# A change to a kernel

A Trainium2 kernel in raw Bass. Each change is traced through the code before it is run; then its result is given, and at the end why.

## The inputs

From the reference program:

~~~python
D_MODEL = 1024
BATCH = 1
SEQ = 512
DEPTH = 1
SSM_HEADS = 16
SSM_HEAD_DIM = 64
SSM_WIDTH = SSM_HEADS * SSM_HEAD_DIM
SSM_GROUPS = 2
SSM_STATE = 128
CONV_WIDTH = 4
CHUNK = 128
CONV_DIM = SSM_WIDTH + 2 * SSM_GROUPS * SSM_STATE
ATT_HEADS = 16
ATT_HEAD_DIM = 64
ATT_WIDTH = ATT_HEADS * ATT_HEAD_DIM
Q_BLOCK = 128
MIX_WIDTH = SSM_WIDTH + ATT_WIDTH
D_FF = 4 * D_MODEL
SPLITS = [SSM_WIDTH,
          SSM_WIDTH + CONV_DIM,
          SSM_WIDTH + CONV_DIM + SSM_HEADS,
          SSM_WIDTH + CONV_DIM + SSM_HEADS + ATT_WIDTH,
          SSM_WIDTH + CONV_DIM + SSM_HEADS + 2 * ATT_WIDTH,
          SSM_WIDTH + CONV_DIM + SSM_HEADS + 3 * ATT_WIDTH]
IN_COLS = SPLITS[-1] + ATT_HEADS
DEEPNORM_ALPHA = (2.0 * DEPTH) ** 0.25
DEEPNORM_BETA = (8.0 * DEPTH) ** -0.25
LN_EPS = 1e-5
RMS_EPS = 1e-5
HEAD_DIM = 64
N_Q_HEADS = 8
N_KV_HEADS = 2
Q_REP = N_Q_HEADS // N_KV_HEADS
ATTN_WIDTH = N_Q_HEADS * HEAD_DIM
KV_WIDTH = N_KV_HEADS * HEAD_DIM
WINDOW = 128
def setup_inputs(seed=0):
    out = dict(first_inputs(seed))
    for name, value in second_inputs(seed + 1).items():
        if name != "x":
            out[name + "_2"] = value
    return out
def setup_inputs(seed=0):
    import zlib
    import numpy as np
    out = dict(_drawn_inputs(seed))
    spreads = {}
    factors = {'conv_b': 6.241,
     'ln1_b': 2.981,
     'ln2_b': 3.117,
     'b_in_2': 3.012,
     'sinks_2': 50.595,
     'ln_v_g_2': 5.92,
     'ln_v_b_2': 25.869,
     'b_spatial_2': 4.199,
     'b_router_2': 3.664,
     'b_gate_2': 8.0,
     'b_up_2': 8.0,
     'b_down_2': 6.376,
     'ln2_b_2': 2.851,
     'b_out_2': 2.905}
    for name, (base, spread) in spreads.items():
        noise = np.random.default_rng([zlib.crc32(name.encode()), seed]).standard_normal(out[name].shape)
        drawn = base * np.exp(spread * noise) if base else spread * noise
        out[name] = __import__('jax').numpy.asarray(drawn.astype(out[name].dtype))
    for name, factor in factors.items():
        out[name] = (out[name] * factor).astype(out[name].dtype)
    return out
~~~

## The kernel

This version passes the check below. Parts that the changes do not touch are left out, as marked.

~~~python
from contextlib import ExitStack
import concourse.bass as bass
from concourse import mybir
F32 = mybir.dt.float32
BF16 = mybir.dt.bfloat16
I32 = mybir.dt.int32
U32 = mybir.dt.uint32
ALU = mybir.AluOpType
ACT = mybir.ActivationFunctionType
AX_X = mybir.AxisListType.X
P = 128
D = 1024
S = 512
T = S // P
KB = D // P
HALF = 512
# ... lines 17 to 30 left out
EXPERTS = 32
# ... lines 32 to 35 left out
TOP_K = 4
CAP = 64
MAX_SLOTS = S * TOP_K // CAP + EXPERTS - 1
LIST = MAX_SLOTS + 1
MOST = S // CAP
SLOT = 4096
RING = 4
# ... lines 43 to 77 left out
class Weights:
    def __init__(self, nc, ctx, A):
        self.plan = plan_weights(A)
        self.index = {c[0]: n for n, c in enumerate(self.plan)}
        self.ring = ctx.enter_context(nc.sbuf_tensor("weight_ring", [P, RING * SLOT], F32))
# ... lines 83 to 88 left out
        self.final = count
# ... lines 90 to 93 left out
        at = (n % RING) * SLOT
# ... lines 95 to 98 left out
    def load(self, sp, keys):
        for key in keys:
# ... lines 101 to 104 left out
            for off, size, src in self.plan[n][2]:
                dst = self.ring[:, at + off:at + off + size].rearrange("p (k n) -> p k n", n=src.shape[-1])
                sp.dma_start(dst, src).then_inc(self.landed[n % RING], 16)
    def upto(self, sp, stop):
# ... lines 109 to 112 left out
def chain(eng, sem):
    count = [0]
    def step(ins):
        count[0] += 1
        ins.then_inc(sem, 1)
        eng.wait_ge(sem, count[0])
    return step
def bc_mid(ap, n):
    return ap.unsqueeze(1).to_broadcast([ap.shape[0], n, ap.shape[-1]])
def bc_last(ap, n):
    return ap.unsqueeze(2).to_broadcast([ap.shape[0], ap.shape[-1], n])
# ... lines 124 to 126 left out
def stage_prepare(nc, A, G):
    with ExitStack() as ctx:
        def sb(name, shape, dt=F32):
            return ctx.enter_context(nc.sbuf_tensor(name, shape, dt))
        sem = G.sem
# ... lines 132 to 143 left out
        ps = G.ps
# ... lines 145 to 154 left out
        def _(pool):
            nc.gpsimd.memset(G.ident[:], 0.0).then_inc(consts, 1)
# ... lines 157 to 168 left out
            keep(G.ident, ALU.not_equal, 0, -1, 1, 1.0).then_inc(ident_ok, 1)
# ... lines 170 to 218 left out
        def _(pe):
            pe.wait_ge(c_in, 16)
            pe.wait_ge(ident_ok, 8)
            nc.tensor.transpose(ps[:, 3, 0:KB], c_rows[:], G.ident[0:KB, 0:KB]).then_inc(c_done, 1)
# ... lines 223 to 230 left out
            for k in range(KB):
# ... lines 232 to 238 left out
                if k == 3:
                    pe.wait_ge(params_in, 16 * 11)
                    nc.tensor.transpose(ps[:, 0, 0:R_ALL], prow[:], G.ident[0:R_ALL, 0:R_ALL]).then_inc(pcol_t, 1)
# ... lines 242 to 271 left out
def stage_streams(nc, A, G):
    with ExitStack() as ctx:
        def sb(name, shape, dt=F32):
            return ctx.enter_context(nc.sbuf_tensor(name, shape, dt))
        sem = G.sem
        ps = G.ps
# ... lines 278 to 288 left out
        rows = sb("sum_rows", [48, S])
# ... lines 290 to 303 left out
        def _(sp):
            G.W.upto(sp, G.W.index[("qkv", 0)] + RING)
            sp.wait_ge(rows_ok, 2)
            sp.dma_start(G.sums_dram[0:16, :], rows[0:16, :]).then_inc(G.sums_out, 16)
            sp.dma_start(G.sums_dram[16:32, :], rows[32:48, :]).then_inc(G.sums_out, 16)
        @block.gpsimd
        def _(pool):
# ... lines 311 to 314 left out
            for m, c0 in ((0, 2 * D), (1, 5 * D)):
                pool.dma_start(bg[:, m, :], A["b_ada"][0:1, c0:c0 + D].to_broadcast([P, D])).then_inc(G.gate_bias_in, 16)
# ... lines 317 to 415 left out
        def _(dve):
# ... lines 417 to 436 left out
            nc.vector.tensor_tensor(G.av[:], v[:], bc_mid(mul[:], T), ALU.mult).then_inc(av_ok, 1)
            def sums():
                dve.wait_ge(sums_done, 1)
                nc.vector.tensor_copy(rows[0:16, :], ps[0:16, 7, :]).then_inc(rows_ok, 1)
                nc.vector.tensor_scalar(rows[32:48, :], ps[32:48, 7, :], -1.0, None, ALU.mult).then_inc(rows_ok, 1)
# ... lines 442 to 468 left out
def stage_mixer(nc, A, G):
# ... lines 470 to 473 left out
    with ExitStack() as ctx:
        def sb(name, shape, dt=F32):
            return ctx.enter_context(nc.sbuf_tensor(name, shape, dt))
        sem = G.sem
        ps = G.ps
# ... lines 479 to 723 left out
        def _(dve):
# ... lines 725 to 756 left out
            def ssm_in(n):
# ... lines 758 to 763 left out
                nc.vector.tensor_tensor(xc[:], ps[:, B_X, :].rearrange("p (h w) -> p h w", w=HEAD),
                                        bc_last(G.dt[:, c, 8 * g:8 * g + 8], HEAD), ALU.mult).then_inc(q["xc_ready"], 1)
# ... lines 766 to 824 left out
class Norm:
    def __init__(self, nc, ctx, G, name, gain, shift):
        def sem(x):
            return G.sem(f"{name}_{x}")
        self.nc, self.G, self.gain, self.shift = nc, G, gain, shift
        self.u_ok, self.var_ok, self.root_ok = sem("u_ok"), sem("var_ok"), sem("root_ok")
        self.normed, self.step, self.gain_in = sem("normed"), sem("step"), sem("gain_in")
# ... lines 832 to 835 left out
        self.chain = None
    def load(self, eng):
        eng.dma_start(self.gb[:, 0, :], self.gain.to_broadcast([P, D])).then_inc(self.gain_in, 16)
        eng.dma_start(self.gb[:, 1, :], self.shift.to_broadcast([P, D])).then_inc(self.gain_in, 16)
    def moments(self, dve, t):
        nc, X = self.nc, self.G.X
# ... lines 842 to 852 left out
        nc, X = self.nc, self.G.X
# ... lines 854 to 858 left out
        nc, X = self.nc, self.G.X
# ... lines 860 to 865 left out
def stage_out(nc, A, G):
    with ExitStack() as ctx:
        def sb(name, shape, dt=F32):
            return ctx.enter_context(nc.sbuf_tensor(name, shape, dt))
        sem = G.sem
        ps = G.ps
# ... lines 872 to 953 left out
        def _(dve):
# ... lines 955 to 1002 left out
            for k in range(4, KB):
                nc.vector.tensor_scalar(G.hT[:, k, (T - 1) * P:], ps[:, TURN[T - 1][1], (k % 4) * P:(k % 4 + 1) * P],
# ... lines 1005 to 1039 left out
def stage_ffn(nc, A, G):
    with ExitStack() as ctx:
        def sb(name, shape, dt=F32):
            return ctx.enter_context(nc.sbuf_tensor(name, shape, dt))
        sem = G.sem
        ps = G.ps
# ... lines 1046 to 1052 left out
        summed = sem("ffn_summed")
        turned, h_ok = sem("turned2"), sem("x2T_ok")
        zeros, zeros_ok = sb("zeros", [P, D]), sem("zeros_ok")
# ... lines 1056 to 1059 left out
        def x_operand(f, name):
# ... lines 1061 to 1063 left out
            return x_quarter(aT if f % 2 else G.hT)(i, j)
# ... lines 1065 to 1072 left out
        def kept(name):
            return products[:, seven.ORDER.index(name)]
        def out_rows(t, h):
            return kept((("P2", "P3"), ("P4", "P5"))[t // 2][h])[:, t % 2, :]
        def bank(f, name, j):
            b = ps[:, seven.BANKS[name] + j, :]
            return b if f % 2 else b.rearrange("p (k n) -> p k n", k=2)
        @block.sync
# ... lines 1081 to 1095 stand in the diff
                    act.wait_ge(seven.done, seven.product(2 * g, "P1", j))
                    nc.scalar.copy(result("C21", j), bank(2 * g, "P1", j)).then_inc(seven.p1_kept, 1)
                for name in seven.ORDER if g == 0 else ():
                    for j in range(2):
                        act.wait_ge(seven.done, seven.product(1, name, j))
                        nc.scalar.copy(kept(name)[:, j, :], bank(1, name, j)).then_inc(seven.kept_act, 1)
            def copy_x(t):
                act.wait_ge(turned, t + 1)
                for half in range(2 if t < T - 1 else 1):
                    nc.scalar.copy(G.hT[:, 4 * half:4 * half + 4, t * P:(t + 1) * P],
# ... lines 1106 to 1115 left out
        def _(pe):
# ... lines 1117 to 1146 left out
            def seven_products(f):
                for name in seven.ORDER:
                    operands_ready(f, name)
                    x, y = x_operand(f, seven.X_OF[name]), y_operand(f, seven.Y_OF[name])
                    for j in range(2):
                        bank_ready(f, name, j)
                        out = bank(f, name, j)
# ... lines 1154 to 1198 left out
        def _(dve):
            def join(g, n, out, a, name, j):
                dve.wait_ge(seven.done, seven.product(2 * g, name, j))
                nc.vector.tensor_tensor(out, a, bank(2 * g, name, j), ALU.add).then_inc(seven.joined, 1)
# ... lines 1203 to 1243 left out
            def down(g):
                f = 2 * g + 1
                y = lambda name: y_operand(f, name)
                def keep(*names):
                    for name in names if g else ():
                        for j in range(2):
                            rows = kept(name)[:, j, :]
                            dve.wait_ge(seven.done, seven.product(f, name, j))
                            seven.wait_kept(dve, g - 1, name, j)
                            nc.vector.tensor_tensor(rows, rows, bank(f, name, j), ALU.add).then_inc(seven.kept_dve, 1)
# ... lines 1254 to 1259 left out
            def down_rows():
                seven.wait_kept(dve, FG - 2, "P4", 1)
                for n, (out, a) in enumerate((("P2", "P1"), ("P6", "P1"), ("P7", "P6"), ("P6", "P5"), ("P4", "P7"),
# ... lines 1263 to 1265 left out
                    nc.vector.tensor_tensor(kept(out), kept(out), kept(a), ALU.add).then_inc(rows_joined, 1)
# ... lines 1267 to 1283 left out
            for t in range(T):
                x, mv = G.X[:, t, :], ln.mv
                for h in range(2):
# ... lines 1287 to 1292 left out
                    nc.vector.scalar_tensor_tensor(out=x[:, at], in0=x[:, at], scalar=ALPHA, in1=out_rows(t, h),
                                                   op0=ALU.mult, op1=ALU.add).then_inc(summed, 1)
                    dve.wait_ge(summed, 2 * t + h + 1)
# ... lines 1296 to 1306 left out
            nc.vector.tensor_copy(G.hT[:, 4:8, (T - 1) * P:], ps[:, 3, :].rearrange("p (k n) -> p k n", n=P)).then_inc(h_ok, 1)
def stage_second(nc, A, G):
    NB = 2 * T
    with ExitStack() as ctx:
        def sb(name, shape, dt=F32):
            return ctx.enter_context(nc.sbuf_tensor(name, shape, dt))
        sem = G.sem
        ps = G.ps
# ... lines 1315 to 1343 left out
        def _(sp):
# ... lines 1345 to 1351 left out
            for dst, src in w:
                sp.dma_start(dst, src).then_inc(q["params"], 16)
# ... lines 1354 to 1356 left out
            sp.dma_start(G.b_router[:], A["b_router_2"][0:1, :].to_broadcast([P, EXPERTS])).then_inc(G.router_in, 16)
# ... lines 1358 to 1362 left out
        def _(pool):
            nc.gpsimd.iota(iota_i[:], pattern=[[1, P]], base=0, channel_multiplier=0).then_inc(q["iota_ok"], 1)
            nc.gpsimd.iota(tok_i[:], pattern=[[P, T]], base=0, channel_multiplier=1).then_inc(q["iota_ok"], 1)
# ... lines 1366 to 1372 left out
            for n in range(NB):
# ... lines 1374 to 1378 left out
                if n == NB - 2:
                    pool.wait_ge(q["gn_mid"], 1)
                    for i, op in ((0, ALU.mult), (1, ALU.add)):
                        nc.gpsimd.tensor_tensor(g[:], g[:], bc_mid(lnr[:, i, :], T), op).then_inc(q["gn_ok"], 1)
# ... lines 1383 to 1431 left out
        def _(pe):
# ... lines 1433 to 1506 left out
            def spatial_turned():
# ... lines 1508 to 1510 left out
                nc.tensor.transpose(ps[:, 7, 0:8], bsp_rows[:], G.ident[0:8, 0:8]).then_inc(q["wt_done"], 1)
# ... lines 1512 to 1584 left out
        def _(dve):
# ... lines 1586 to 1632 left out
            def spatial_weights():
                dve.wait_ge(q["wt_done"], 1)
                for h in range(2):
                    nc.vector.tensor_tensor(wspT[:, 4 * h:4 * h + 4, :], ps[:, 4 + h, :].rearrange("p (g n) -> p g n", n=P),
                                            bc_mid(G.tri[:], 4), ALU.mult).then_inc(q["wt_ok"], 1)
# ... lines 1638 to 1649 left out
            def gate_scaled():
                dve.wait_ge(q["groot_ok"], 1)
                step(nc.vector.reciprocal(gs[:, 3, :], gs[:, 2, :]))
                nc.vector.tensor_tensor(g3, g3, bc_last(gs[:, 3, :], HEAD), ALU.mult).then_inc(q["gn_mid"], 1)
# ... lines 1654 to 1689 left out
            tail = chain(dve, ln.step)
            def finish(t):
                dve.wait_ge(q["y_done"], t + 1)
                x, mv = G.X[:, t, :], ln.mv
                x2 = x.rearrange("p (h n) -> p h n", h=2)
                nc.vector.tensor_tensor(x2, x2, ps[:, 2 * (t % 2):2 * (t % 2) + 2, :], ALU.add).then_inc(q["y_read"], 1)
# ... lines 1696 to 1707 left out
            rl = chain(dve, q["rl_step"])
            def choose(t):
                dve.wait_ge(q["rl_done"], t + 1)
                nc.vector.tensor_tensor(G.logits[:, t, :], ps[:, 6 + t % 2, 0:EXPERTS], G.b_router[:], ALU.add)\
# ... lines 1712 to 1728 left out
            nc.vector.tensor_copy(G.hT[:, 4:8, (T - 1) * P:T * P], ps[:, 5, :].rearrange("p (k n) -> p k n", n=P))\
                .then_inc(q["h_ok"], 1)
            choose(3)
def stage_route(nc, A, G):
    TK = T * TOP_K
    E = EXPERTS
    ctx = G.stage
    def sb(name, shape, dt=F32):
        return ctx.enter_context(nc.sbuf_tensor(name, shape, dt))
    sem = G.sem
    ps = G.ps
    X = G.experts
    top, idx, neg = G.top, G.top_at, G.neg_top
    iota, rank, steps, tok, tok2, upper, place = G.iota, G.rank, G.steps, G.tok, G.tok2, G.upper, G.place
    idxf = sb("choice_expert", [P, T, TOP_K])
    ex = sb("gate_exp", [P, T, TOP_K])
    gsum = sb("gate_sum", [P, 2, T])
    oh = sb("choice_onehot", [P, TK, E])
    pick = sb("picked", [P, TK, E])
    mem = sb("members", [P, T, E])
    cmpn = sb("count_steps", [P, E, MOST - 1])
    sel = sb("choice_position", [P, TK])
    cmpp = sb("position_steps", [P, TK, MOST - 1])
    over = sb("over", [P, TK])
# ... lines 1753 to 1758 stand in the diff
    G.late_tiles += [slothot[:, 4 * n:4 * n + 4].rearrange("p a b s -> p (a b s)") for n in range(4)]
    nrow = sb("slots_row", [P, E])
    key = sb("order_key", [E, E])
    sq = sb("order_square", [E, E])
    n_col, k_col, r_col, p_col, u_col = (sb(x, [E, 1]) for x in (
        "slots_col", "key_col", "rank_col", "place_col", "upto_col"))
    M = X.place_onehot
    diag = sb("place_diag", [E, E])
    tab = sb("upto_and_order", [E, 2, E])
    before = sb("slots_before", [E, E])
    Z = sb("slot_places", [E, LIST])
    upto = sb("upto_row", [P, 2, E])
    sef = sb("slot_expertf", [P, LIST])
    new = sb("slot_new", [P, LIST])
# ... lines 1773 to 1778 stand in the diff
    share_ok, share_turned, tables_ok = (sem("rt_" + x) for x in ("share_ok", "share_turned", "gate_matrix_T_ok"))
    G.share_T_ok = tables_ok
    block = G.block
    @block.sync
    def _(sp):
# ... lines 1784 to 1786 left out
    def _(pool):
# ... lines 1788 to 1791 left out
        nc.gpsimd.indirect_dma_start(X.xg[:], None, G.h_dram[:, :], bass.IndirectOffsetOnAxis(X.ids[:, 0:1], 0))\
            .then_inc(G.xg_in, 16)
    @block.scalar
    def _(act):
        for m, name in enumerate(("b_gate_2", "b_up_2")):
            act.dma_start(X.b_rows[:, m, :], A[name][0]).then_inc(X.rows_in[m], 16)
        for t in range(T):
            nc.scalar.activation(ex[:, t, :], top[:, t, 0:TOP_K], ACT.Exp, bias=neg[:, t:t + 1],
                                 accum_out=gsum[:, 0, t:t + 1]).then_inc(q["exp_ok"], 1)
        act.wait_ge(share_turned, 1)
        nc.scalar.copy(X.share_T[:], ps[0:E, 5, :]).then_inc(tables_ok, 1)
        act.wait_ge(tables_ok, 1)
    @block.tensor
    def _(pe):
        pe.wait_ge(q["mem_ok"], 1)
        for t in range(T):
            m = nc.tensor.matmul(ps[:, 2, 0:E], G.ones[:], mem[:, t, :], start=(t == 0), stop=(t == T - 1))
        m.then_inc(q["cnt_done"], 1)
        for t in range(T):
            for b in range(t):
                nc.tensor.matmul(ps[:, 1, t * E:(t + 1) * E], G.ones[:], mem[:, b, :], start=(b == 0), stop=False)
            m = nc.tensor.matmul(ps[:, 1, t * E:(t + 1) * E], G.strict[:], mem[:, t, :], start=(t == 0), stop=True)
        m.then_inc(q["cnt_done"], 1)
        pe.wait_ge(share_ok, 1)
        for t in range(T):
            x = nc.tensor.transpose(ps[0:E, 5, t * P:(t + 1) * P], share[:, t, :], G.ident[:])
        x.then_inc(share_turned, 1)
        one = G.ones[0:E, :]
        pe.wait_ge(place_ok, 1)
        nc.tensor.matmul(ps[:, 6, 0:E], one, diag[:], start=True, stop=True).then_inc(hop, 1)
        pe.wait_ge(tab_ok, 1)
        nc.tensor.matmul(ps[:, 7, 0:2 * E], one, tab[:].rearrange("p a e -> p (a e)"), start=True, stop=True)
        nc.tensor.matmul(ps[0:E, 7, 2 * E:2 * E + 1], tab[:, 0, :], G.ones[0:E, 0:1], start=True, stop=True)\
            .then_inc(hop, 1)
        pe.wait_ge(before_ok, 1)
        nc.tensor.matmul(ps[:, 6, 2 * E:3 * E], one, before[:], start=True, stop=True).then_inc(hop, 1)
        pe.wait_ge(Z_ok, 1)
        nc.tensor.matmul(ps[:, 7, 4 * E:4 * E + LIST], one, Z[:], start=True, stop=True).then_inc(hop, 1)
        X.turn_bias(pe, ps, 0)
        for c in range(TK):
            pe.wait_ge(q["hot_ok"], c // 8 + 1)
            x = nc.tensor.matmul(ps[:, 3, 0:2 * LIST], colhot[:, c, :],
                                 slothot[:, c].rearrange("p a s -> p (a s)"), start=(c == 0), stop=(c == TK - 1))
        x.then_inc(q["list_done"], 1)
    @block.vector
    def _(dve):
        step = chain(dve, q["step"])
        nc.vector.memset(new[:, 0:1], 0.0)
        step(nc.vector.tensor_copy(idxf[:], idx[:, :, 0:TOP_K]))
        step(nc.vector.tensor_tensor(oh[:], bc_mid(iota[:, 0:E], TK), bc_last(idxf[:].rearrange("p t k -> p (t k)"), E),
                                     ALU.is_equal))
        nc.vector.tensor_reduce(mem[:], oh[:].rearrange("p (t k) e -> p t e k", k=TOP_K), AX_X, ALU.add)\
# ... lines 1844 to 1846 left out
        step(nc.vector.tensor_tensor(G.gates[:], ex[:], bc_last(gsum[:, 1, :], TOP_K), ALU.mult))
        step(nc.vector.tensor_tensor(pick[:], oh[:], bc_last(G.gates[:].rearrange("p t k -> p (t k)"), E), ALU.mult))
        nc.vector.tensor_reduce(share[:], pick[:].rearrange("p (t k) e -> p t e k", k=TOP_K), AX_X, ALU.add)\
            .then_inc(share_ok, 1)
        dve.wait_ge(q["cnt_done"], 1)
        step(nc.vector.tensor_tensor(cmpn[:], bc_last(ps[:, 2, 0:E], MOST - 1), bc_mid(steps[:], E), ALU.is_gt))
        step(nc.vector.tensor_reduce(nrow[:], cmpn[:], AX_X, ALU.add))
        step(nc.vector.tensor_scalar(nrow[:], nrow[:], 1.0, None, ALU.add))
        eye, numbers, own = G.ident[0:E, 0:E], iota[0:E, 0:E], tok[0:E, 0:1]
        nc.vector.scalar_tensor_tensor(out=key[:], in0=nrow[0:E, :], scalar=float(E), in1=numbers, op0=ALU.mult,
                                       op1=ALU.subtract)
        step(nc.vector.tensor_tensor(sq[:], nrow[0:E, :], eye, ALU.mult))
# ... lines 1859 to 1864 left out
        step(nc.vector.tensor_scalar(M[:], place[:], r_col[:, 0:1], None, ALU.is_equal))
# ... lines 1866 to 1871 left out
        oh4 = oh[:].rearrange("p (t k) e -> p t k e", k=TOP_K)
        pick4 = pick[:].rearrange("p (t k) e -> p t k e", k=TOP_K)
        for t in range(T):
            x = nc.vector.tensor_tensor(pick4[:, t], oh4[:, t], bc_mid(ps[:, 1, t * E:(t + 1) * E], TOP_K), ALU.mult)
        dve.wait_ge(hop, 1)
        nc.vector.tensor_scalar(before[:], ps[0:E, 6, 0:E], p_col[:, 0:1], n_col[:, 0:1], ALU.is_gt, ALU.mult)\
# ... lines 1878 to 1881 left out
        nc.vector.tensor_copy(upto[:], ps[:, 7, 0:2 * E].rearrange("p (a e) -> p a e", e=E))
        step(nc.vector.tensor_copy(u_col[:], ps[0:E, 7, 2 * E:2 * E + 1]))
        nc.vector.tensor_scalar(Z[:], iota[0:E, 0:LIST], u_col[:, 0:1], None, ALU.is_ge).then_inc(Z_ok, 1)
        step(nc.vector.tensor_tensor(cmpp[:], bc_last(sel[:], MOST - 1), bc_mid(steps[:], TK), ALU.is_ge))
        step(nc.vector.tensor_reduce(over[:], cmpp[:], AX_X, ALU.add))
        nc.vector.scalar_tensor_tensor(out=col[:], in0=over[:], scalar=-float(CAP), in1=sel[:], op0=ALU.mult, op1=ALU.add)
        dve.wait_ge(hop, 3)
        step(nc.vector.tensor_tensor(pick[:], oh[:], bc_mid(ps[:, 6, 2 * E:3 * E], TK), ALU.mult))
        step(nc.vector.tensor_reduce(sl[:], pick[:], AX_X, ALU.add))
        step(nc.vector.tensor_tensor(sl[:], sl[:], over[:], ALU.add))
        choice_gates = G.gates[:].rearrange("p t k -> p (t k)")
        for h in range(2):
            at = slice(8 * h, 8 * h + 8)
            nc.vector.tensor_tensor(colhot[:, at, :], bc_mid(rank[:], 8), bc_last(col[:, at], P), ALU.is_equal)
            step(nc.vector.tensor_tensor(slothot[:, at, 0, :], bc_mid(iota[:, 0:LIST], 8), bc_last(sl[:, at], LIST),
                                         ALU.is_equal))
            step(nc.vector.tensor_tensor(slothot[:, at, 1, :], slothot[:, at, 0, :], bc_last(choice_gates[:, at], LIST),
                                         ALU.mult))
            x = slothot[:, at, 0, :].rearrange("p (t k) s -> p t k s", k=TOP_K)
# ... lines 1901 to 1909 stand in the diff
        dve.wait_ge(hop, 4)
        step(nc.vector.tensor_scalar(sef[:], ps[:, 7, 4 * E:4 * E + LIST], float(E - 1), None, ALU.min))
        nc.vector.tensor_scalar(G.slot_bias[:], sef[:], 2.0 * KB, None, ALU.mult)
        nc.vector.tensor_scalar(G.slot_need[:], sef[:], 16.0, 16.0, ALU.mult, ALU.add)
        step(nc.vector.tensor_tensor(new[:, 1:], sef[:, 1:], sef[:, 0:LIST - 1], ALU.subtract))
# ... lines 1915 to 1920 stand in the diff
    return half.rearrange("p (n k) -> p k n", k=2)[:, j % 2, :]
class Experts:
    MATS = 3
    PARTS = 4
    B_BIAS = 2
    def __init__(self, nc, ctx, A, G):
        self.nc, self.A = nc, A
        self.ring = ctx.enter_context(nc.sbuf_tensor("expert_ring", [P, self.MATS + 1, KB, D], F32))
        self.bias_T = ctx.enter_context(nc.sbuf_tensor("expert_bias_T", [P, EXPERTS * 2 * KB], F32))
        self.b_down = ctx.enter_context(nc.sbuf_tensor("b_down_rows", [EXPERTS, D], F32))
        self.place_onehot = ctx.enter_context(nc.sbuf_tensor("place_onehot", [EXPERTS, EXPERTS], F32))
        self.b_rows = G.hT[0:EXPERTS, 0:4, :].rearrange("p (m k) s -> p m (k s)", m=2)
# ... lines 1933 to 1936 left out
        self.share_T = ctx.enter_context(nc.sbuf_tensor("gate_matrix_T", [EXPERTS, S], F32))
        self.landed = [[ctx.enter_context(nc.semaphore(f"expert_landed{m}_{c}")) for c in range(self.PARTS)]
                       for m in range(self.MATS)]
    def load(self, sp, m, c, e, place=None):
        w = self.A[("w_gate_2", "w_up_2", "w_down_2")[m]][0]
        k0, nk = c * KB // self.PARTS, KB // self.PARTS
        src = w[bass.ds(e, 1), k0 * P:(k0 + nk) * P, :].rearrange("a (p k) n -> p (a k) n", p=P)
        sp.dma_start(self.ring[:, m if place is None else place, k0:k0 + nk, :], src).then_inc(self.landed[m][c], 16)
    def turn_bias(self, pe, ps, m):
        pe.wait_ge(self.rows_in[m], 16)
        for k in range(KB):
            rows = paired_rows(self.b_rows[:, m, (k % 2) * HALF:(k % 2 + 1) * HALF], k // 2)
            x = self.nc.tensor.matmul(ps[:, self.B_BIAS, (m * KB + k) * EXPERTS:(m * KB + k + 1) * EXPERTS],
                                      rows, self.place_onehot[:], start=True, stop=True)
        return x
    def prefetch(self, sp):
        for m in range(self.MATS):
            for c in range(self.PARTS):
                self.load(sp, m, c, 0)
def stage_experts(nc, A, G):
    X = G.experts
    PARTS = X.PARTS
    ctx = G.stage
    def sb(name, shape, dt=F32):
        return ctx.enter_context(nc.sbuf_tensor(name, shape, dt))
    sem = G.sem
    ps = G.ps
# ... lines 1964 to 1966 left out
    gt, up, sg = (x.rearrange("p (k c) -> p k c", c=CAP) for x in G.late_tiles[3:6])
    hT, xTu = (x.rearrange("p (j n) -> p j n", n=P) for x in G.late_tiles[6:8])
    tick = sb("tick", [1, 4])
    names = ("tick_ok ids_ok x_turned xg_ok xu_ok g_copied u_copied g_turned u_turned g_biased g_clamped sg_ok gated "
             "u_biased u_clamped hT_ok bias_sum bias_added "
# ... lines 1972 to 1980 stand in the diff
    mv = sb("ln2b_mv", [P, T, 4])
    gain_shift = G.hT[:, 4:8, :].rearrange("p (a k) s -> p a (k s)", a=2)
    moved = [sem(f"ex_gate_moved{c}") for c in range(PARTS)]
    used = [[sem(f"ex_{x}_used{c}") for c in range(PARTS)] for x in ("gate", "up", "down")]
    q["g_done"], q["u_done"], q["d_done"] = (x[PARTS - 1] for x in used)
    B_G, B_U, B_D, B_X, B_GT, B_UT = 0, 1, 2, 3, 4, 5
    lower, higher = slice(0, CAP), slice(CAP, P)
    block = G.block
    def loop(eng, body):
        last = eng.value_load(G.last_slot[0:1, 0:1], min_val=EXPERTS - 1, max_val=MAX_SLOTS - 1)
        body(1, True)
        with eng.Fori(2, last + 1) as i:
            body(i, False)
        return last
    def need(eng, i):
        src = G.slot_need[0:1, i:i + 1] if isinstance(i, int) else G.slot_need[0:1, bass.ds(i, 1)]
        return eng.value_load(src, min_val=16, max_val=16 * EXPERTS)
    @block.sync
    def _(sp):
        for c in range(PARTS):
# ... lines 2001 to 2003 left out
        for p in range(1, EXPERTS):
            end = sp.value_load(G.end_slot[0:1, p - 1:p], min_val=p, max_val=MAX_SLOTS)
            e = sp.value_load(G.order[0:1, p:p + 1], min_val=0, max_val=EXPERTS - 1)
            turns = [1, 2]
            if p + 1 < EXPERTS:
                following = sp.value_load(G.order[0:1, p + 1:p + 2], min_val=0, max_val=EXPERTS - 1)
                turns.insert(GATE_TURN[p % PERIOD], 0)
            for m in turns:
                for c in range(PARTS):
                    if m == 0:
                        sp.wait_ge(moved[c], end)
                        X.load(sp, 0, c, following, X.MATS)
                    else:
                        sp.wait_ge(used[m][c], end)
                        X.load(sp, m, c, e)
        for a, name in enumerate(("ln2_g_2", "ln2_b_2")):
            sp.dma_start(gain_shift[:, a, :], A[name][0:1, :].to_broadcast([P, D])).then_inc(q["gain_in"], 16)
# ... lines 2021 to 2025 left out
    def _(pool):
# ... lines 2027 to 2030 left out
        def gather(i):
            at = slice(i, i + 1) if isinstance(i, int) else bass.ds(i, 1)
# ... lines 2033 to 2035 left out
            nc.gpsimd.indirect_dma_start(xg[:], None, G.h_dram[:, :], bass.IndirectOffsetOnAxis(ids[:, 0:1], 0))\
                .then_inc(G.xg_in, 16)
        def body(i, first):
            pool.wait_ge(q["x_turned"], i + 1)
            gather(i + 1)
        nc.gpsimd.memset(tick[:, 0:2], 0.0).then_inc(q["tick_ok"], 1)
        pool.wait_ge(q["tick_ok"], 1)
        nc.gpsimd.memset(tick[:, 2:3], 0.0).then_inc(held, 1)
        nc.gpsimd.memset(tick[:, 3:4], 0.0).then_inc(q["ids_ok"], 1)
        pool.wait_ge(q["x_turned"], 1)
# ... lines 2046 to 2076 stand in the diff
            return tile[:].rearrange("p k n -> p (k n)")
        def side_by_side(tile):
            return tile.rearrange("q (a k p) -> q a k p", a=2, k=2)
        def paired(bank):
            return bank.rearrange("q (a p k) -> q a k p", a=2, k=2)
        def x_for_gate(i):
# ... lines 2083 to 2086 left out
        def gate_copy(i):
            act.wait_ge(q["g_done"], i + 1)
# ... lines 2089 to 2099 left out
        def store(i):
            act.wait_ge(q["y_ok"], i + 1)
            for h in range(2):
                act.dma_start(G.y_dram[bass.ds(i * CAP, CAP), h * HALF:(h + 1) * HALF],
                              y[h * CAP:(h + 1) * CAP, :]).then_inc(G.y_out, 16)
        def move_gate(i):
            at = G.slot_source[0:1, i:i + 1] if isinstance(i, int) else G.slot_source[0:1, bass.ds(i, 1)]
            source = act.value_load(at, min_val=0, max_val=3 * KB * D)
            landed = need(act, i)
            flat_ring = X.ring[:].rearrange("p m k n -> p (m k n)")
            size = KB * D // PARTS
            for c in range(PARTS):
                act.wait_ge(X.landed[0][c], landed)
                nc.scalar.copy(flat_ring[:, c * size:(c + 1) * size], flat_ring[:, bass.ds(source + c * size, size)])\
                    .then_inc(moved[c], 1)
        def body(i, first):
# ... lines 2116 to 2118 left out
            if not (isinstance(i, int) and i == 0):
                store(i - 1)
            sigmoid(i)
            up_copy(i)
            x_for_up(i + 1)
        act.wait_ge(q["bias_turned"], 1)
        nc.scalar.copy(X.bias_T[:].rearrange("p (e q) -> p q e", q=2 * KB),
                       ps[:, X.B_BIAS, :].rearrange("p (q e) -> p q e", e=EXPERTS)).then_inc(q["bias_ok"], 1)
# ... lines 2127 to 2134 stand in the diff
            nc.scalar.activation(mv[:, t, 2:3], mv[:, t, 2:3], ACT.Sqrt).then_inc(q["root_ok"], 1)
    @block.tensor
    def _(pe):
        def turn(src, bank, done):
            for j in range(4):
                cols = paired_rows(src, j) if src is xg else src[:, j * P:(j + 1) * P]
                m = nc.tensor.transpose(ps[:, bank, j * P:(j + 1) * P], cols, G.ident[:])
# ... lines 2142 to 2147 left out
        def turn_gate(i):
            pe.wait_ge(q["g_copied"], i + 1)
            if not (isinstance(i, int) and i == 0):
                pe.wait_ge(q["g_biased"], i)
            turn(gate_tok, B_GT, "g_turned")
        def turn_up(i):
            pe.wait_ge(q["u_copied"], i + 1)
            if not (isinstance(i, int) and i == 0):
                pe.wait_ge(q["u_biased"], i)
            turn(up_tok, B_UT, "u_turned")
        def bias_sum(t):
            if t == 0:
                pe.wait_ge(G.share_T_ok, 1)
            if t:
                pe.wait_ge(q["bias_added"], t)
# ... lines 2163 to 2166 left out
        def product(lhs, bank, m, parts, landed, slot=None):
            for c in parts:
                if slot is None:
                    pe.wait_ge(X.landed[m][c], landed)
                else:
                    pe.wait_ge(moved[c], slot)
                for k in range(c * KB // PARTS, (c + 1) * KB // PARTS):
                    for h in range(2):
                        x = nc.tensor.matmul(ps[h * CAP:(h + 1) * CAP, bank, :],
                                             lhs[:, k % 4, (k // 4) * CAP:(k // 4 + 1) * CAP],
                                             X.ring[:, m, k, h * HALF:(h + 1) * HALF],
                                             start=(k == 0), stop=(k == KB - 1))
                x.then_inc(used[m][c], 1)
        def down(i, landed, free):
# ... lines 2181 to 2183 left out
            if free:
                pe.wait_ge(q["y_ok"], i)
            product(hT, B_D, 2, range(PARTS), landed)
        def body(i, first):
# ... lines 2188 to 2193 left out
            product(xTg, B_G, 0, range(PARTS // 2), now, None if zero else i)
# ... lines 2195 to 2197 left out
            product(xTg, B_G, 0, range(PARTS // 2, PARTS), now, None if zero else i)
# ... lines 2199 to 2206 left out
            product(xTu, B_U, 1, range(PARTS), now)
            if first:
                bias_sum(1 if zero else 3)
        X.turn_bias(pe, ps, 1).then_inc(q["bias_turned"], 1)
        turn_x(0, True)
        pe.wait_ge(X.down_rows_in, 16)
        body(0, True)
# ... lines 2214 to 2219 stand in the diff
            src = G.slot_bias[0:1, i:i + 1] if isinstance(i, int) else G.slot_bias[0:1, bass.ds(i, 1)]
            at = dve.value_load(src, min_val=0, max_val=(EXPERTS - 1) * 2 * KB)
            return X.bias_T[:, bass.ds(at + which * KB, KB)].unsqueeze(2).to_broadcast([P, KB, CAP])
        def turned_product(bank):
            return ps[:, bank, :].rearrange("p (k c) -> p k c", c=CAP)
        def gate(i):
            cols = columns(i, 0)
            dve.wait_ge(q["g_turned"], i + 1)
            nc.vector.tensor_tensor(gt, turned_product(B_GT), cols, ALU.add).then_inc(q["g_biased"], 1)
            dve.wait_ge(q["g_biased"], i + 1)
# ... lines 2230 to 2232 left out
        def hidden(i):
            cols = columns(i, 1)
            dve.wait_ge(q["u_turned"], i + 1)
            nc.vector.tensor_tensor(up, turned_product(B_UT), cols, ALU.add).then_inc(q["u_biased"], 1)
            dve.wait_ge(q["u_biased"], i + 1)
# ... lines 2238 to 2242 left out
            nc.vector.scalar_tensor_tensor(out=hT.rearrange("p j (h c) -> p (j h) c", c=CAP), in0=up, scalar=1.0,
                                           in1=gt, op0=ALU.add, op1=ALU.mult).then_inc(q["hT_ok"], 1)
        def result(i, first):
            dve.wait_ge(q["d_done"], i + 1)
            if not first:
                dve.wait_ge(G.y_out, i * 32)
            at = slice(i, i + 1) if isinstance(i, int) else bass.ds(i, 1)
            nc.vector.tensor_scalar(y, ps[:, B_D, :], G.slot_gates[:, at], None, ALU.mult).then_inc(q["y_ok"], 1)
        def add_bias(t):
            dve.wait_ge(q["bias_sum"], t + 1)
            x = G.X[:, t, :].rearrange("p (h n) -> p h n", h=2)
            nc.vector.scalar_tensor_tensor(out=x, in0=x, scalar=ALPHA, in1=ps[:, 6:8, :], op0=ALU.mult, op1=ALU.add)\
                .then_inc(q["bias_added"], 1)
        def body(i, first):
            hidden(i - 1)
            result(i - 1, first)
            dve.wait_ge(q["hT_ok"], i)
            if first:
                add_bias(2)
            gate(i)
            if first:
# ... lines 2264 to 2286 stand in the diff
            nc.vector.tensor_scalar(mv[:, t, 2:3], mv[:, t, 1:2], EPS, None, ALU.add).then_inc(q["var_ok"], 1)
            nc.vector.scalar_tensor_tensor(out=x, in0=x, scalar=mv[:, t, 0:1], in1=gain_shift[:, 0, :], op0=ALU.subtract,
                                           op1=ALU.mult).then_inc(q["centred"], 1)
            dve.wait_ge(q["root_ok"], t + 2)
            step(nc.vector.reciprocal(mv[:, t, 3:4], mv[:, t, 2:3]))
# ... lines 2292 to 2294 left out
def make_shared(nc, ctx, A):
    def sb(name, shape, dt=F32):
        return ctx.enter_context(nc.sbuf_tensor(name, shape, dt))
    def sem(name):
        return ctx.enter_context(nc.semaphore(name))
    G = Shared()
    G.ps = ctx.enter_context(nc.psum_tensor("banks", [P, 8, HALF], F32))
    G.ident, G.tri, G.strict, G.ones, G.late = (sb(x, [P, P]) for x in ("ident", "tri", "strict", "ones", "late"))
    G.ident_bf, G.causal_bf, G.before_bf = (sb(x, [P, P], BF16) for x in ("ident_bf", "causal_bf", "before_bf"))
    G.pcol = sb("param_cols", [P, P])
    G.mod2 = sb("mod2_cols", [P, 2 * KB])
    G.c_act = sb("c_act", [P, KB])
# ... lines 2307 to 2313 stand in the diff
    G.router_in = sem("router_in")
    return G
def stage_route_and_experts(nc, A, G):
    with ExitStack() as ctx:
        G.stage = ctx
        G.block = ctx.enter_context(nc.Block())
        stage_route(nc, A, G)
        stage_experts(nc, A, G)
def run_stage(nc, A, G, stage, last=False):
    with ExitStack() as ctx:
        made = []
        def sem(name):
            made.append(ctx.enter_context(nc.semaphore(name)))
            return made[-1]
        G.sem = sem
        stage(nc, A, G)
        if not last:
# ... lines 2331 to 2335 left out
def build(nc, A):
    with ExitStack() as ctx:
        G = make_shared(nc, ctx, A)
        def sbc(c, name, shape, dt=F32):
            return c.enter_context(nc.sbuf_tensor(name, shape, dt))
        with ExitStack() as first:
            G.W = Weights(nc, first, A)
            with ExitStack() as gates:
                G.gate = sbc(gates, "gates", [P, 2, D])
                mixed = ExitStack()
                G.mixT = sbc(mixed, "mixT", [P, 2 * KB, S])
                with ExitStack() as m:
                    G.xbcT = sbc(m, "xbcT", [P, XB, S])
                    G.w_dtf = sbc(m, "w_dtf", [P, KB, 32])
                    G.head_rows = sbc(m, "head_rows", [P, 48])
                    G.d_col = sbc(m, "d_col", [P, KB])
                    G.dt = sbc(m, "dt", [P, T, 16])
                    G.av = sbc(m, "rates", [P, T, 32])
                    G.acs = sbc(m, "acs", [P, 64])
                    G.decays = sbc(m, "decays", [P, 128])
# ... lines 2356 to 2358 left out
                G.X = ctx.enter_context(nc.sbuf_tensor("X", [P, T, D], F32, side="right"))
                with ExitStack() as y:
                    G.Y = sbc(y, "Y1", [P, 2, D])
# ... lines 2362 to 2364 left out
            G.w_router = ctx.enter_context(nc.sbuf_tensor("w_router", [P, KB, EXPERTS], F32, side="right"))
            G.b_router = ctx.enter_context(nc.sbuf_tensor("b_router", [P, EXPERTS], F32, side="right"))
            G.logits = ctx.enter_context(nc.sbuf_tensor("router_logits", [P, T, EXPERTS], F32, side="right"))
            G.top = ctx.enter_context(nc.sbuf_tensor("top8", [P, T, 8], F32, side="right"))
            G.top_at = ctx.enter_context(nc.sbuf_tensor("top8_index", [P, T, 8], U32, side="right"))
            G.iota, G.rank, G.steps, G.tok, G.tok2, G.upper, G.place = (
                ctx.enter_context(nc.sbuf_tensor("route_" + name, shape, F32, side="right"))
                for name, shape in (("iota", [P, P]), ("rank", [P, P]), ("steps", [P, MOST - 1]), ("tok", [P, T]),
                                    ("tok2", [P, T]), ("upper", [P, 1]), ("place", [EXPERTS, EXPERTS])))
            G.neg_top = ctx.enter_context(nc.sbuf_tensor("neg_top", [P, T], F32, side="right"))
            run_stage(nc, A, G, stage_second)
        G.gates = sbc(ctx, "choice_gates", [P, T, TOP_K])
        G.choice_row = sbc(ctx, "choice_row", [P, T * TOP_K], I32)
        G.slot_tokens = sbc(ctx, "slot_tokens", [P, LIST], I32)
        G.slot_bias = sbc(ctx, "slot_bias_at", [P, LIST], I32)
# ... lines 2380 to 2385 stand in the diff
        with ExitStack() as e:
            G.experts = Experts(nc, e, A, G)
            run_stage(nc, A, G, stage_route_and_experts, last=True)
_INS = ['x', 'c', 'w_ada', 'b_ada', 'w_in', 'conv_w', 'conv_b', 'dt_bias', 'a_log', 'd_skip',
        'ssm_norm_w', 'f_bias', 'attn_norm_w', 'w_out', 'ln1_g', 'ln1_b', 'w_ff_in', 'w_ff_out',
# ... lines 2391 to 2393 left out
_OUTS = [((1, S, D), 'float32')]
def kernel(**inputs):
# ... lines 2396 to 2401 left out
    for name in _INS:
        a = _np.ascontiguousarray(inputs[name])
        arrays[f"in_{name}_dram"] = a
        args[name] = nc.dram_tensor(f"in_{name}_dram", a.shape, _mybir.dt.from_np(a.dtype), kind="ExternalInput").ap()
    for i, (shape, dtype) in enumerate(_OUTS):
        dt = _mybir.dt.from_np(_np.dtype(dtype))
        args["out"] = nc.dram_tensor(f"out_{i}_dram", shape, dt, kind="ExternalOutput").ap()
# ... lines 2409 to 2412 left out
~~~

## The check

Each version is built for the chip and then run in the instruction-level simulator with its race detector on. The run must end, and the outputs must be finite and agree with the reference within bounds. A version can fail by a data race, a semaphore race, a deadlock, NaN or inf, wrong values, a read of memory that it has not written, or a refusal by the build. The simulator fills memory that was never written with NaN and refuses most reads of bytes that still belong to an earlier tile.

## Change 1, to the kernel above

~~~diff
--- before.py
+++ after.py
@@ -1081,15 +1081,15 @@
         def _(sp):
             ln.load(sp)
             G.W.upto(sp, G.W.index[("q2",)] + RING)
-            sp.wait_ge(G.y_zeroed, 16 * (-(-(MAX_SLOTS - EXPERTS) * CAP // P)))
+            sp.wait_ge(G.y_zeroed, 16 * (-(-(LIST - EXPERTS) * CAP // P)))
         @block.gpsimd
         def _(pool):
             nc.gpsimd.memset(zeros[:], 0.0).then_inc(zeros_ok, 1)
         @block.scalar
         def _(act):
             act.wait_ge(zeros_ok, 1)
-            for r in range(EXPERTS * CAP, MAX_SLOTS * CAP, P):
-                n = min(P, MAX_SLOTS * CAP - r)
+            for r in range(EXPERTS * CAP, LIST * CAP, P):
+                n = min(P, LIST * CAP - r)
                 act.dma_start(G.y_dram[r:r + n, :], zeros[0:n, :]).then_inc(G.y_zeroed, 16)
             for g in range(FG):
                 for j in range(2):
@@ -1753,6 +1753,7 @@
     sl = sb("choice_slot", [P, TK])
     col = sb("choice_col", [P, TK])
     rowf = sb("choice_rowf", [P, TK])
+    kept, final = sb("choice_kept_back", [P, TK]), sb("final_slot", [P, 1])
     colhot = sb("col_onehot", [P, TK, P])
     slothot = sb("slot_token_gate", [P, TK, 2, LIST])
     G.late_tiles = [colhot[:, 4 * n:4 * n + 4, :].rearrange("p a s -> p (a s)") for n in range(4)]
@@ -1773,6 +1774,7 @@
     names = "step exp_ok mem_ok cnt_done hot_ok hot_used list_done".split()
     q = {x: sem("rt_" + x) for x in names}
     share = sb("gate_matrix", [P, T, E])
+    place_list_ok = G.place_list_ok = sem("rt_token_place_ok")
     place_ok, tab_ok, before_ok, Z_ok, hop, list_ok, ids_ok = (sem("rt_" + x) for x in (
         "place_ok", "tab_ok", "before_ok", "slot_places_ok", "hop", "list_ok", "ids_ok"))
     G.list_ok = list_ok
@@ -1901,9 +1903,11 @@
             for t in range(2):
                 y = nc.vector.tensor_scalar(x[:, t], x[:, t], tok2[:, 2 * h + t:2 * h + t + 1], None, ALU.mult)
             y.then_inc(q["hot_ok"], 1)
-        step(nc.vector.scalar_tensor_tensor(out=rowf[:], in0=sl[:], scalar=float(CAP), in1=col[:], op0=ALU.mult,
-                                            op1=ALU.add))
-        nc.vector.tensor_copy(G.choice_row[:], rowf[:])
+        nc.vector.scalar_tensor_tensor(out=rowf[:], in0=sl[:], scalar=float(CAP), in1=col[:], op0=ALU.mult, op1=ALU.add)
+        step(nc.vector.tensor_scalar(final[:], upto[:, 0, E - 1:E], -1.0, None, ALU.add))
+        step(nc.vector.tensor_scalar(kept[:], sl[:], final[:, 0:1], float(2 * LIST * CAP), ALU.is_equal, ALU.mult))
+        step(nc.vector.tensor_tensor(rowf[:], rowf[:], kept[:], ALU.add))
+        nc.vector.tensor_scalar(G.choice_row[:], rowf[:], float(MAX_SLOTS * CAP), None, ALU.min)
         nc.vector.tensor_scalar(G.last_slot[:], upto[:, 0, E - 1:E], -1.0, None, ALU.add)
         nc.vector.tensor_copy(G.end_slot[:], upto[:, 0, :])
         nc.vector.tensor_copy(G.order[:], upto[:, 1, :])
@@ -1915,6 +1919,7 @@
         nc.vector.tensor_scalar(G.slot_source[:], new[:], float(3 * KB * D), None, ALU.mult)
         dve.wait_ge(q["list_done"], 1)
         nc.vector.tensor_copy(G.slot_gates[:], ps[:, 3, LIST:2 * LIST])
+        nc.vector.tensor_scalar(G.slot_place[:], ps[:, 3, 0:LIST], 0.5, None, ALU.mult).then_inc(place_list_ok, 1)
         nc.vector.tensor_scalar(G.slot_tokens[:], ps[:, 3, 0:LIST], upper[:, 0:1], None, ALU.add).then_inc(list_ok, 1)
 def paired_rows(src, j):
     half = src[:, (j // 2) * 2 * P:(j // 2 + 1) * 2 * P]
@@ -1972,9 +1977,13 @@
              "y_ok stored bias_turned bias_ok gain_in var_ok root_ok centred scaled step out_done").split()
     q = {x: sem("ex_" + x) for x in names}
     held = sem("ex_held")
-    row_in = [sem(f"ex_row_in{c}") for c in range((T - 1) * TOP_K)]
-    sum_in, pair_in = sem("ex_sum_in"), sem("ex_pair_in")
-    pair = X.ring[:, 0, KB - 1, :]
+    row_in = [sem(f"ex_row_in{c}") for c in range(T * TOP_K)]
+    final_hot = G.hT[:, 0, :]
+    away, final_at = sb("tile_starts", [P, T]), sb("final_token_at", [P, T])
+    away_ok, at_ok, hot_ok, summed, merged = (sem("ex_" + x) for x in (
+        "tile_starts_ok", "final_token_ok", "final_hot_ok", "tile_summed", "tile_merged"))
+    SUMS = (6, 0, 4, 6)
+    BY_DVE = 2
     def plain(n):
         return X.ring[:, X.MATS, n, :] if n < KB else X.ring[:, 0, n - KB, :]
     stats = sb("ln2b_stats", [P, T, 2, 6])
@@ -2046,31 +2055,15 @@
         gather(1)
         last = loop(pool, body)
         pool.wait_ge(G.xg_in, last * 16 + 32)
-        pool.wait_ge(G.y_out, last * 32 + 32)
+        pool.wait_ge(q["g_done"], last + 1)
+        for c in range(PARTS):
+            pool.wait_ge(moved[c], last + 2)
+        pool.wait_ge(G.y_out, last * 32)
         nc.gpsimd.tensor_tensor(tick[:, 2:3], tick[:, 0:1], tick[:, 0:1], ALU.add).then_inc(q["stored"], 1)
         pool.wait_ge(q["stored"], 1)
-        pool.wait_ge(q["bias_added"], T)
-        def choice(dst, t, k, sem, add=False):
-            c = t * TOP_K + k
-            at = bass.IndirectOffsetOnAxis(G.choice_row[:, c:c + 1], 0)
-            if add:
-                nc.gpsimd.indirect_dma_start(dst, None, G.y_dram[:, :], at, compute_op=ALU.add).then_inc(sem, 16)
-            else:
-                nc.gpsimd.indirect_dma_start(dst, None, G.y_dram[:, :], at).then_inc(sem, 16)
-        def four(t):
-            for k in range(TOP_K):
-                n = t * TOP_K + k
-                choice(plain(n), t, k, row_in[n])
-        end = T - 1
-        four(0)
-        choice(G.X[:, end, :], end, 0, sum_in, True)
-        choice(pair, end, 2, pair_in)
-        four(1)
-        pool.wait_ge(sum_in, 16)
-        choice(G.X[:, end, :], end, 1, sum_in, True)
-        pool.wait_ge(pair_in, 16)
-        choice(pair, end, 3, pair_in, True)
-        four(2)
+        for n in range(T * TOP_K):
+            nc.gpsimd.indirect_dma_start(plain(n), None, G.y_dram[:, :],
+                                         bass.IndirectOffsetOnAxis(G.choice_row[:, n:n + 1], 0)).then_inc(row_in[n], 16)
     @block.scalar
     def _(act):
         def flat(tile):
@@ -2127,8 +2120,7 @@
         x_for_gate(0)
         x_for_up(0)
         body(0, True)
-        last = loop(act, body)
-        store(last)
+        loop(act, body)
         nc.scalar.activation(tick[:, 3:4], tick[:, 0:1], ACT.Sqrt).then_inc(q["root_ok"], 1)
         for t in range(T):
             act.wait_ge(q["var_ok"], t + 1)
@@ -2214,6 +2206,27 @@
         last = loop(pe, body)
         turn_up(last)
         down(last, need(pe, last), True)
+        def tile_sum(t):
+            if t == T - 1:
+                pe.wait_ge(merged, 1)
+            for h in range(2):
+                bank = ps[:, SUMS[t] + h, :]
+                rows = slice(h * CAP, (h + 1) * CAP)
+                m = nc.tensor.matmul(bank, final_hot[rows, t * P:(t + 1) * P], y[rows, :], start=True, stop=(t < BY_DVE))
+                for k in range(TOP_K if t >= BY_DVE else 0):
+                    n = t * TOP_K + k
+                    if h == 0:
+                        pe.wait_ge(row_in[n], 16)
+                    m = nc.tensor.matmul(bank, G.ident[:], plain(n)[:, h * HALF:(h + 1) * HALF], start=False,
+                                         stop=(k == TOP_K - 1))
+            m.then_inc(summed, 1)
+        pe.wait_ge(hot_ok, 1)
+        pe.wait_ge(q["g_biased"], last + 1)
+        pe.wait_ge(q["u_biased"], last + 1)
+        pe.wait_ge(q["bias_added"], T)
+        pe.wait_ge(q["y_ok"], last + 1)
+        for t in range(T):
+            tile_sum(t)
     @block.vector
     def _(dve):
         def columns(i, which):
@@ -2264,23 +2277,36 @@
                 add_bias(3)
         dve.wait_ge(G.h_out, 16 * T)
         add_bias(0)
+        nc.vector.tensor_scalar(away[:], G.iota[:, 0:T], -float(P), None, ALU.mult).then_inc(away_ok, 1)
         dve.wait_ge(q["bias_ok"], 1)
         gate(0)
         add_bias(1)
         last = loop(dve, body)
+        dve.wait_ge(away_ok, 1)
+        dve.wait_ge(G.place_list_ok, 1)
+        nc.vector.tensor_scalar(final_at[:], away[:], G.slot_place[:, bass.ds(last, 1)], None, ALU.add).then_inc(at_ok, 1)
+        dve.wait_ge(at_ok, 1)
+        nc.vector.tensor_tensor(final_hot.rearrange("p (t n) -> p t n", n=P), bc_mid(G.iota[:], T),
+                                bc_last(final_at[:], P), ALU.is_equal).then_inc(hot_ok, 1)
         hidden(last)
+        step = chain(dve, q["step"])
+        def add_rows(t):
+            x = G.X[:, t, :]
+            for k in range(TOP_K):
+                dve.wait_ge(row_in[t * TOP_K + k], 16)
+                step(nc.vector.tensor_tensor(x, x, plain(t * TOP_K + k), ALU.add))
+        dve.wait_ge(q["bias_added"], T)
+        add_rows(0)
         result(last, False)
-        step = chain(dve, q["step"])
         dve.wait_ge(q["gain_in"], 32)
         for t in range(T):
             x = G.X[:, t, :]
-            for k in range(TOP_K if t < T - 1 else 0):
-                dve.wait_ge(row_in[t * TOP_K + k], 16)
-                step(nc.vector.tensor_tensor(x, x, plain(t * TOP_K + k), ALU.add))
-            if t == T - 1:
-                dve.wait_ge(sum_in, 32)
-                dve.wait_ge(pair_in, 32)
-                step(nc.vector.tensor_tensor(x, x, pair, ALU.add))
+            if 0 < t < BY_DVE:
+                add_rows(t)
+            dve.wait_ge(summed, t + 1)
+            x2 = x.rearrange("p (h n) -> p h n", h=2)
+            nc.vector.tensor_tensor(x2, x2, ps[:, SUMS[t]:SUMS[t] + 2, :], ALU.add).then_inc(merged, 1)
+            dve.wait_ge(merged, t + 1)
             nc.vector.bn_stats(stats[:, t, 0, :], x[:, 0:HALF])
             step(nc.vector.bn_stats(stats[:, t, 1, :], x[:, HALF:]))
             step(nc.vector.bn_aggr(mv[:, t, 0:2], stats[:, t].rearrange("p a b -> p (a b)")))
@@ -2307,7 +2333,7 @@
     G.hT = sb("hT", [P, KB, S])
     G.sums_dram = nc.dram_tensor("running_sums", [32, S], F32)
     G.h_dram = nc.dram_tensor("h_halves", [2 * S, HALF], F32)
-    G.y_dram = nc.dram_tensor("expert_rows", [MAX_SLOTS * CAP, D], F32)
+    G.y_dram = nc.dram_tensor("expert_rows", [LIST * CAP, D], F32)
     G.h_out, G.y_out, G.y_zeroed = sem("h_out"), sem("y_out"), sem("y_zeroed")
     G.sums_out, G.decays_ok, G.dtf_in = sem("sums_out"), sem("decays_ok"), sem("dtf_in")
     G.gate_bias_in, G.xg_in = sem("gate_bias_in"), sem("xg_in")
@@ -2380,6 +2406,7 @@
         G.slot_need = sbc(ctx, "slot_need", [P, LIST], I32)
         G.end_slot = sbc(ctx, "end_slot", [P, EXPERTS], I32)
         G.slot_gates = sbc(ctx, "slot_gates", [P, LIST])
+        G.slot_place = sbc(ctx, "slot_token_place", [P, LIST])
         G.order = sbc(ctx, "expert_order", [P, EXPERTS], I32)
         G.slot_source = sbc(ctx, "slot_source", [P, LIST], I32)
         G.last_slot = sbc(ctx, "last_slot", [P, 1], I32)
~~~

### Trace

1. The hunks in the diff's order.
 - `stage_ffn`: the zeroing of `G.y_dram` runs to `LIST * CAP`; the `y_zeroed` count follows it.
 - `stage_route` tiles: new `kept`, `final`. Semaphore `place_list_ok`.
 - `stage_route` DVE: `rowf` is raised where the slot is the final one, and `choice_row` is clamped to `MAX_SLOTS * CAP`. New `G.slot_place`.
 - `stage_experts` names: 16 `row_in`; `final_hot` on `G.hT[:, 0, :]`; `away`, `final_at`; five semaphores; `SUMS`; `sum_in`, `pair_in`, `pair` go.
 - Pool tail: new waits on `g_done` and `moved`, the one on `y_out` lowered to `last * 32`; 16 plain gathers replace the old ones, some of which accumulated.
 - ACT tail: `store(last)` goes.
 - PE tail: `tile_sum`, into banks 6/7, 0/1, 4/5, 6/7.
 - DVE: `away`, `final_at`, `final_hot`, `add_rows`, and a merge from PSUM.
 - `make_shared` and `build`: `y_dram` is LIST*CAP rows; `G.slot_place` is [P, 64].

2. Sizes. MAX_SLOTS = 512*4/64 + 31 = 63 and LIST = 64. The zeroing loop runs r = 2048, 2176, ..., 3968: 16 DMAs of n = 128. The wait is 16 * (32*64/128) = 16*16 = 256, and 16 DMAs give 256. The last one covers rows 3968 to 4095, and `y_dram` has 4096 rows. This agrees.

3. Do the redirected rows read zeros? A choice in the final slot gets 2*64*64 = 8192 added and is clamped to 4032. Row 4032 lies in the last zeroed block, and stores reach at most slot last-1 <= 61, rows below 3968. Other choices have slot at most 61 and rows below 3968, so the clamp leaves them alone. Closed by `float(MAX_SLOTS * CAP), None, ALU.min`.

4. DVE order in the route hunk. `rowf` has no increment of its own, but the `final` instruction behind it goes through `step`, as does `kept`, before `rowf + kept` reads them. `key` before `sq` has the same form, and the Trainium skill's VectorE page says that one intervening DVE op removes the stale read. `upto`, `sl` and `col` were written several steps earlier. `final[:, 0:1]` is an fp32 [P, 1] pointer scalar beside an immediate, which is legal.

5. Does `slot_place` name the token? `slot_tokens` is the same PSUM row plus `upper`, indexing `h_dram` of 2*S rows, with `tok2` as the factor; the lines that fill `tok2` are left out, and 0.5 fits a doubled token index. An empty column gives place 0, hence a one at token 0, but its `slot_gates` is 0, so its `y` row is 0. `away` is 0, -128, -256, -384, and `final_at[c, t]` equals n just when token = 128t + n. Sound.

6. Who else uses `G.hT[:, 0, :]`? `b_rows` covers partitions 0..31 of blocks 0..3, read by `turn_bias`. PE increments `bias_turned`, ACT follows with `bias_ok`, and DVE waits `bias_ok` before `gate(0)`, long before writing `final_hot`. `gain_shift` is blocks 4..7. No overlap.

7. PE banks. Banks 6/7 are last read by `add_bias`, closed by `bias_added >= T`. Banks 4/5 are closed by `g_biased` and `u_biased >= last + 1`. Bank 1 is read by `up_copy`, and `turn_up(last)` waits `u_copied`; bank 0 has the same in `turn_gate`. Tile 3 reuses 6/7 after `merged >= 1`. `y` is closed by `y_ok >= last + 1`. Contractions of 64 rows start at partitions 0 and 64. Each h has its own bank, so one `start` does not clear the other's bits.

8. The `y_out` count. `body(1..last)` on ACT stores slots 0..last-1, two DMAs each: last*32. Both `result(last, False)` and the pool wait for exactly that. The loss of `store(last)` matches `y_out, last * 32`.

9. The loss of `store(last)` also drops the pool's old evidence that ACT had finished with the ring that `plain(n)` overwrites. The replacements are `pool.wait_ge(q["g_done"], last + 1)` and `pool.wait_ge(moved[c], last + 2)`. `g_done` is `used[0][3]`, incremented once per gate product, slots 0..last: last + 1. That one is met.

10. Can `moved[c]` reach last + 2? The only printed increment is in `move_gate(i)`: one per call for each c. The ACT body's lines that call it are left out, so the printed waits must fix the count.
 - PE at slot i waits `moved[c] >= i` before reading `X.ring[:, 0]`, and slot 0 waits on `landed`, not `moved`.
 - SP refills the staging place after `moved[c] >= end`, where `end` is the first slot of the expert whose weights sit there.
 - Both need the value i to mean that the move for slot i is complete. A count one ahead would let PE read before the copy, and SP overwrite the staging copy before ACT reads it.
 So the move for slot 1 gives 1, and the move for slot i gives i.

11. How far ahead does ACT move? The copy into ring place 0 for slot i+1 must follow the gate product of slot i and precede that of slot i+1. `gate_copy(i)` waits `g_done >= i + 1`, so the place for it is `body(i)`, moving slot i+1. First trip: `body(0)` gives moved = 1. `body(1)`: 2. Middle, i = 20: 21. `body(last)`: last + 1, the look-ahead move. That move fits the tables: `sef` is clamped to 31 and `slot_need` there is 512, equal to 32 loads of 16. Moving i+2 would destroy the weights of slot i+1 before its product, and at last = 62 it would index 64 in a 64-entry table.

12. Is there an increment after the loop or before it? The ACT tail around the loop is printed in full: `x_for_gate(0)`, `x_for_up(0)`, `body(0, True)`, `loop(act, body)`, then the Sqrt activations. None touches `moved`. The value stops at last + 1, while the pool asks for last + 2. The pool's xg count does reach (last + 2)*16, since the gather for slot 0 stands in the route stage and `gather(1)` comes before the loop; `moved` has no such extra start for slot 0.

13. The consequence. The pool stops before the 16 gathers, so `row_in[0]` stays 0. DVE stops in `add_rows(0)` at `dve.wait_ge(row_in[t * TOP_K + k], 16)`, before `result(last, False)`. PE then stops at `q["y_ok"], last + 1`, and ACT at `var_ok`. Nothing else can raise `moved`.

14. Remaining places. The new SBUF is a few hundred bytes per partition. Semaphores grow by 8 net; the whole total cannot be formed. The added operands are legal for their engines, and no gather accumulates any more.

15. Weighing. Values, banks and reuse of `hT` close. The wait of last + 2 on a counter that the PE and SP waits pin at last + 1 is met on every schedule, ahead of any output. The one reservation is that the lines calling `move_gate` are not printed. The forecast is a hang.

Verdict before the run: it deadlocks (chance of passing: 10 in 100).

### Result

The version deadlocked.

~~~text
DeadlockException: Deadlock detected!
simulate(): machine quiescent with 45 timeline(s) still parked — deadlock:
  core 0 I-10040: parked on SemWait { wait: SyncWait { sync_type: semaphore, id: 193, ant_name: Some("ex_var_ok"), wait_mode: sem_ge_imm, wait_value: Some(1), wait_reg: None }, receive_overhead_ns: 8 }
  core 0 I-10423: parked on SemWait { wait: SyncWait { sync_type: semaphore, id: 198, ant_name: Some("ex_y_ok"), wait_mode: sem_ge_reg, wait_value: None, wait_reg: Some("PE_tmp_10375") }, receive_overhead_ns: 29 }
[cut]
~~~

## Trying a fix

Steps 10 to 13 found this. The printed part, cut after two of 45 timelines, fits step 13: ACT parked on `ex_var_ok` for 1, PE on `ex_y_ok` with its register. The `moved[c]` wait has to ask for last + 1; an extra move would likely leave the tables.

~~~diff
--- before.py
+++ after.py
@@ -2058,5 +2058,5 @@
         pool.wait_ge(q["g_done"], last + 1)
         for c in range(PARTS):
-            pool.wait_ge(moved[c], last + 2)
+            pool.wait_ge(moved[c], last + 1)
         pool.wait_ge(G.y_out, last * 32)
         nc.gpsimd.tensor_tensor(tick[:, 2:3], tick[:, 0:1], tick[:, 0:1], ALU.add).then_inc(q["stored"], 1)
~~~

At last + 1 the pool gets past `moved[c]` once the look-ahead move has finished, so ring places 0 and 3 are free for the 16 gathers, and `row_in` releases DVE, then PE and ACT. No other count or space changes. The tail's merge, the redirected rows and the banks have never run; read again, they close. The remaining risk is a second fault there, or a left-out line that calls `move_gate` differently. Chance of passing: 87 in 100.

The patched version passed the check.

The run confirms that one wait held up the tail and that last + 1 is a total `moved[c]` reaches; the patched version was not run on a chip. The patch cures the fault and gives up nothing: the 16 plain gathers, the PSUM merge and the dropped `store(last)` all stay. That a further move would leave the tables was not tested; by step 11 it holds at last = 62. The printed lines show no second place to mend.

## Why change 1 failed

A wait above the total of its counter's increments never ends. The total comes from the code: the waits of PE and SP on `moved[c]` make the move for slot i give i, and `.then_inc(moved[c], 1)` is its one printed increment.

Before the change the Pool tail did not wait on `moved`. It waited for `last * 32 + 32` on `y_out`: `store(last)` was issued after a wait for `y_ok`, which DVE raises only after ACT's `sigmoid(last)`, and that stands on ACT's queue behind every move.

A chip would hang too: the Trainium skill's page on hangs lists unsatisfiable semaphore waits as a cause.

The trace in hindsight. Steps 10 to 12 decided it: they pinned `moved` at last + 1 from the PE and SP waits, and the run of the patched version agrees with that number.

One phrase in step 12 is false: "None touches `moved`". Its list includes `body(0, True)` and `loop(act, body)`, which by step 11 make every increment, last + 1 in all; the other calls in that list add none.

The placing of `move_gate` in steps 10 to 12 is an inference, since the calling lines and the bodies of `x_for_gate` and `x_for_up` are left out. Step 7 likewise takes `up_copy` as the reader of bank 1 from unprinted lines. The passing run shows that `moved` reaches last + 1, and it found no fault in the bank reuse or the redirected rows.

To carry over. When a change adds an end-of-loop wait on a counter, count the increments made before, in and after the loop that do not themselves depend on that wait, and wait for no more than that total. Where the lines that make them are not at hand, the waits of other engines on the counter can show which step gives which value, as here. Check separately whether each look-ahead counter also counts slot 0: here `xg_in` reaches last + 2 units, `moved` only last + 1.
